# A change to a kernel

A Trainium2 kernel in Tile for eight cores. Each change is traced through the code before it is run; then its result is given, and at the end why.

## The inputs

From the reference program:

~~~python
D_MODEL = 1024
BATCH = 1
SEQ = 1024
DEPTH = 2
ALPHA = (2 * DEPTH) ** 0.25
BETA = (8 * DEPTH) ** -0.25
N_EVEN = (DEPTH + 1) // 2
N_ODD = DEPTH // 2
CHUNK = 128
A_WIDTH = D_MODEL // 2
A_GROUPS = 4
A_GROUP_DIM = A_WIDTH // A_GROUPS
B_HEADS = 8
B_KV_HEADS = 2
B_HEAD_DIM = (D_MODEL // 2) // B_HEADS
CMP_STRIDE = 16
CMP_BLOCK = 2 * CMP_STRIDE
SEL_BLOCK = 64
N_SELECT = 16
WINDOW = 512
Q_BLOCK = 128
N_BUCKETS = 32
MAX_DISTANCE = 1024
CONV_WIDTH = 31
FFN_HIDDEN = ((8 * D_MODEL // 3 + 255) // 256) * 256
PROJ_WIDTH = 2 * A_WIDTH + B_HEADS * B_HEAD_DIM + 6 * B_KV_HEADS * B_HEAD_DIM + 3 * B_HEADS
NEG_INF = -1e30
FORCE = 1e9
kernel_name = "hybrid_gmlp_nsa_conformer_deepnorm"
~~~

The reference program's inputs, by name, type and shape, before any split over the cores:

~~~text
x: bfloat16 [1, 1024, 1024]
rel_bias: bfloat16 [32, 8]
hyb_w_in: bfloat16 [1, 1024, 2328]
hyb_w_out: bfloat16 [1, 1024, 1024]
gmlp_ln_g: bfloat16 [1, 512]
gmlp_ln_b: bfloat16 [1, 512]
gmlp_w_s: bfloat16 [1, 4, 128, 128]
gmlp_b_s: bfloat16 [1, 4, 128]
cmp_pe_k: bfloat16 [1, 32, 64]
cmp_w1_k: bfloat16 [1, 2048, 64]
cmp_w2_k: bfloat16 [1, 64, 64]
cmp_pe_v: bfloat16 [1, 32, 64]
cmp_w1_v: bfloat16 [1, 2048, 64]
cmp_w2_v: bfloat16 [1, 64, 64]
conv_w_in: bfloat16 [1, 1024, 2048]
conv_b_in: bfloat16 [1, 2048]
conv_dw_w: bfloat16 [1, 31, 1024]
conv_dw_b: bfloat16 [1, 1024]
conv_ln_g: bfloat16 [1, 1024]
conv_ln_b: bfloat16 [1, 1024]
conv_w_out: bfloat16 [1, 1024, 1024]
conv_b_out: bfloat16 [1, 1024]
ffn_w_gate: bfloat16 [2, 1024, 2816]
ffn_w_up: bfloat16 [2, 1024, 2816]
ffn_w_down: bfloat16 [2, 2816, 1024]
norm_mix_g: bfloat16 [2, 1024]
norm_mix_b: bfloat16 [2, 1024]
norm_ffn_g: bfloat16 [2, 1024]
norm_ffn_b: bfloat16 [2, 1024]
~~~

## The kernel

This version passes the check below.

~~~python
import numpy as np
import ml_dtypes
import concourse.bass as bass
import concourse.tile as tile
from concourse import mybir
from concourse.masks import make_identity
AF = mybir.ActivationFunctionType
ALU = mybir.AluOpType
AX = mybir.AxisListType
BF = mybir.dt.bfloat16
F32 = mybir.dt.float32
P = 128
D = 1024
T = 1024
HID = 2816
ALPHA = 4 ** 0.25
EPS = 1e-5
MASK = -1e30
FLOOR = -1e29
BUCKET_START = [0, 1, 2, 3, 4, 5, 6, 7, 8, 9, 10, 11, 12, 13, 14, 15, 16, 21, 27, 35, 46, 59, 77, 99,
                128, 166, 216, 280, 363, 470, 609, 790]
WIN = 512
L_S = 1151
L_W = 767
L_C = 2016
OFF_G, OFF_W, OFF_C = 0, L_S, L_S + L_W
L_ALL = 8 * 512
def input_shard_spec():
    return {"rel_bias": (None, ("core_a", "core_b", "hbm"))}
def _one_hot():
    starts = np.array(BUCKET_START)
    oh = np.zeros((33, L_ALL), np.float32)
    def put(off, dists, limit=None):
        for n, d in enumerate(dists):
            if d < 0 or (limit is not None and d >= limit):
                oh[32, off + n] = 1.0
            else:
                oh[np.searchsorted(starts, d, side="right") - 1, off + n] = 1.0
    put(OFF_G, 1023 - np.arange(L_S))
    put(OFF_W, 639 - np.arange(L_W), WIN)
    put(OFF_C, 992 - np.arange(L_C))
    return oh.astype(ml_dtypes.bfloat16)
def kernel(tc, ins, outs):
    nc = tc.nc
    groups = [list(range(8))]
    pid = nc.partition_id()
    order = tc.manual_schedule()
    order.__enter__()
    x = ins["x"][0]
    w_in = ins["hyb_w_in"][0]
    oh_dram = nc.inline_tensor(_one_hot(), name="bucket_onehot")
    gtab = nc.dram_tensor("gtab", [8, 512], BF)
    const = tc.alloc_tile_pool(name="const", bufs=1)
    ring = tc.alloc_tile_pool(name="ring", bufs=9)
    work = tc.alloc_tile_pool(name="work", bufs=2)
    psA = tc.alloc_tile_pool(name="psA", bufs=4, space=bass.MemoryType.PSUM)
    psT = tc.alloc_tile_pool(name="psT", bufs=2, space=bass.MemoryType.PSUM)
    sync_dep = mybir.DependencyInfo(mybir.DependencyClass.Sync, mybir.DependencyReason.DATA)
    w_dmas, hold = [], []
    def wtile(src, kt, n, depth=3):
        t = ring.tile([P, kt, n], BF, name="wt", tag="wt")
        d = nc.sync.dma_start(t[:], src)
        for h in hold:
            tc.add_manual_dep(d.ins, h.name, sync_dep, reason="leave the queues to the exchange")
        hold.clear()
        if len(w_dmas) >= depth:
            tc.add_manual_dep(d.ins, w_dmas[-depth].ins.name, sync_dep, reason="bounded prefetch depth")
        w_dmas.append(d)
        return t
    ones = const.tile([P, 512], BF, name="ones")
    nc.vector.memset(ones[:], 1.0)
    ident = const.tile([P, P], BF, name="ident")
    make_identity(nc, ident[:])
    ident_a = const.tile([P, P], BF, name="ident_a")
    nc.vector.tensor_scalar(ident_a[:], ident[:], ALPHA, None, ALU.mult)
    flip = const.tile([P, P], BF, name="flip")
    nc.gpsimd.memset(flip[:], 0.0)
    nc.gpsimd.affine_select(out=flip[:], in_=flip[:], pattern=[[1, P]], compare_op=ALU.not_equal, fill=1.0, base=-127,
                            channel_multiplier=1)
    identf = const.tile([P, P], F32, name="identf")
    nc.vector.tensor_copy(identf[:], ident[:])
    mhalf = const.tile([P, 1], F32, name="mhalf")
    nc.gpsimd.memset(mhalf[:], -0.5)
    def rsqrt_to(out, var):
        tmp = work.tile([P, 1], F32, name="rs_tmp")
        nc.vector.tensor_scalar(tmp[:], var, EPS, None, ALU.add)
        nc.gpsimd.tensor_tensor(out, tmp[:], mhalf[:], ALU.pow)
    att = tc.alloc_tile_pool(name="att", bufs=1)
    psS = tc.alloc_tile_pool(name="psS", bufs=2, space=bass.MemoryType.PSUM)
    w_in_k = w_in.rearrange("(k p) n -> p k n", p=P)
    def cols(name, layer, lo, n):
        return ins[name][layer].rearrange("(k p) n -> p k n", p=P)[:, :, lo:lo + n]
    def keep_warm(n):
        ps = psA.tile([P, 512], F32, name="psa", tag="a")
        for _ in range(n):
            nc.tensor.matmul(ps[:], ones[:, 0:P], ones[:], start=True, stop=True)
    xo = att.tile([P, D], BF, name="xo")
    nc.sync.dma_start(xo[:], x[bass.ds(pid * P, P), :])
    w_qkv = [wtile(w_in_k[:, :, 1024:1536], 8, 512)]
    early = tc.alloc_tile_pool(name="early", bufs=1)
    oh = early.tile([33, L_ALL], BF, name="oh")
    nc.sync.dma_start(oh[:], oh_dram[:, :])
    tbl = att.tile([33, 1], BF, name="tbl")
    nc.vector.memset(tbl[32:33, :], MASK)
    nc.sync.dma_start(tbl[0:32, :], ins["rel_bias"][:, :])
    w_qkv += [wtile(w_in_k[:, :, lo:lo + n], 8, n) for lo, n in ((1536, 512), (2048, 280))]
    K_S, K_W, K_C, V_C, Q_, V_S, V_W, G_, BLK = 0, 64, 128, 192, 256, 320, 385, 450, 456
    send = att.tile([P, 8, BLK], BF, name="send")
    rcv = att.tile([P, 8, BLK], BF, name="rcv")
    q_s = att.tile([P, T], BF, name="q_s")
    q_w = att.tile([P, T], BF, name="q_w")
    kcT = att.tile([P, 63], BF, name="kcT")
    v_c = att.tile([63, 65], BF, name="v_c")
    nc.gpsimd.memset(send[:, :, V_S + 64:V_S + 65], 1.0)
    nc.gpsimd.memset(send[:, :, V_W + 64:BLK], 1.0)
    nc.gpsimd.memset(q_s[64:128, :], 0.0)
    nc.gpsimd.memset(q_w[0:64, :], 0.0)
    nc.gpsimd.memset(kcT[64:128, :], 0.0)
    nc.gpsimd.memset(v_c[:, 64:65], 1.0)
    pe = att.tile([32, 2, 64], BF, name="pe")
    nc.gpsimd.dma_start(pe[:, 0, :], ins["cmp_pe_k"][0])
    nc.gpsimd.dma_start(pe[:, 1, :], ins["cmp_pe_v"][0])
    w2 = att.tile([P, 64], BF, name="w2")
    nc.gpsimd.dma_start(w2[0:64, :], ins["cmp_w2_k"][0])
    nc.gpsimd.dma_start(w2[64:128, :], ins["cmp_w2_v"][0])
    brow = const.tile([P, 4 * D], BF, name="brow")
    nc.vector.memset(brow[:], 0.0)
    def transpose_into(dst, src, n):
        pt = psT.tile([P, 8, P], BF, name="pst", tag="t")
        for k in range(n):
            nc.tensor.transpose(pt[:, k, :], src[:, k * P:(k + 1) * P], ident[:])
        return nc.vector.tensor_copy(dst, pt[:, 0:n, :])
    xoT = const.tile([P, 8, P], BF, name="xoT")
    keep_warm(6)
    transpose_into(xoT[:], xo, 8)
    keep_warm(4)
    gs = [att.tile([P, 512], BF, name=f"gs{b}") for b in range(2)]
    ps = psA.tile([P, 512], F32, name="psa", tag="a")
    for k in range(8):
        nc.tensor.matmul(ps[:], xoT[:, k, :], w_qkv[0][:, k, :], start=(k == 0), stop=(k == 7))
    nc.vector.tensor_scalar(send[:, :, Q_:Q_ + 64], ps[:].rearrange("p (s d) -> p s d", s=8), 0.125, None, ALU.mult)
    for b in range(2):
        ps = psA.tile([P, 512], F32, name="psa", tag="a")
        for r in range(4):
            c = b * 4 + r
            nc.tensor.matmul(ps[32 * r:32 * r + 32, :], tbl[:].broadcast_to([33, 32]), oh[:, c * 512:(c + 1) * 512], start=True,
                             stop=True, tile_position=(0, 32 * r))
        (nc.scalar.copy if b else nc.vector.tensor_copy)(gs[b][:], ps[:])
    def kv_cols(w, los, width, dests, copy):
        ps = psA.tile([P, 512], F32, name="psa", tag="a")
        for j, lo in enumerate(los):
            for k in range(8):
                nc.tensor.matmul(ps[:, j * P:j * P + width], xoT[:, k, :], w[:, k, lo:lo + width], start=(k == 0), stop=(k == 7))
        for j, off in enumerate(dests):
            last = copy(send[:, :, off:off + 64].rearrange("p (g s) d -> p g s d", g=2),
                        ps[:, j * P:(j + 1) * P].rearrange("p (g d) -> p g d", g=2).unsqueeze(2).broadcast_to([P, 2, 4, 64]))
        return ps
    kv_cols(w_qkv[1], (0, 256), P, (K_C, K_S), nc.scalar.copy)
    kv_cols(w_qkv[1], (128, 384), P, (V_C, V_S), nc.vector.tensor_copy)
    kv_cols(w_qkv[2], (0,), P, (K_W,), nc.scalar.copy)
    ps = kv_cols(w_qkv[2], (128,), 152, (V_W,), nc.vector.tensor_copy)
    sent = nc.vector.tensor_copy(send[:, :, G_:G_ + 3], ps[:, 128:152].rearrange("p (s d) -> p s d", s=8))
    with tc.collective(replica_groups=groups, shared_outs=[rcv[:]], sems=1) as cc:
        (recv,) = cc.sems
        inc = cc.remote_dma_broadcast_einops(rcv[:], send[:], remote_sem=recv, rearrange="R p S f -> S p R f")
        cc.wait_inc(recv, inc, acquire=[rcv[:]])
    for b in range(2):
        nc.sync.dma_start(gtab[b * 4:b * 4 + 4, :], gs[b][0:P:32, :])
    w_uv = [None, None]
    w_uv[1] = wtile(w_in_k[:, :, 512:1024], 8, 512)
    gflat = gtab[:, :].flatten()
    def toeplitz(off, parts, step, n):
        a = gflat[off:off + n].unsqueeze(0).broadcast_to([parts, n])
        v = [list(p) for p in a.ap]
        v[0] = [step, parts]
        return bass.AP(tensor=a.tensor, offset=a.offset, ap=v)
    tab_s = att.tile([P, T], BF, name="tab_s")
    tab_w = att.tile([P, 640], BF, name="tab_w")
    tab_c = att.tile([P, T], BF, name="tab_c")
    nc.gpsimd.memset(tab_c[64:128, :], 0.0)
    nc.sync.dma_start(tab_s[:], toeplitz(OFF_G, P, 1, T))
    nc.sync.dma_start(tab_w[:], toeplitz(OFF_W, P, 1, 640))
    nc.sync.dma_start(tab_c[0:64, :], toeplitz(OFF_C, 64, 16, T))
    wsn = att.tile([P, 4, P], BF, name="wsn")
    nc.gpsimd.dma_start(wsn[:], ins["gmlp_w_s"][0].rearrange("g t s -> t g s"))
    prm = const.tile([P, P], BF, name="prm")
    rows = {}
    n_rows = 0
    for nm in ("gmlp_b_s", "norm_mix_g", "norm_mix_b", "norm_ffn_g", "norm_ffn_b", "conv_ln_g", "conv_ln_b"):
        ap = ins[nm][0] if nm == "gmlp_b_s" else ins[nm].rearrange("l (k p) -> (l k) p", p=P)
        for layer in range(ap.shape[0] // 8):
            rows[f"{nm}{layer}"] = n_rows + 8 * layer
        rows[nm] = n_rows
        nc.gpsimd.dma_start(prm[n_rows:n_rows + ap.shape[0], :], ap)
        n_rows += ap.shape[0]
    prmT = const.tile([P, P], F32, name="prmT")
    dwT = const.tile([P, 31, 8], F32, name="dwT")
    wsT = att.tile([P, 4, P], BF, name="wsT")
    kv_c = att.tile([P, T + 32], BF, name="kv_c")
    pt = psT.tile([P, 8, P], BF, name="pst", tag="t")
    nc.tensor.transpose(pt[:, 1, 0:32], pe[:].rearrange("p a b -> p (a b)"), ident[0:32, 0:32])
    nc.vector.tensor_copy(kv_c[:, T:T + 32], pt[:, 1, 0:32])
    def turn_small():
        pt = psS.tile([P, 8, P], BF, name="pst", tag="s")
        nc.tensor.transpose(pt[:, 0, 0:n_rows], prm[0:n_rows, :], ident[0:n_rows, 0:n_rows])
        for g in range(4):
            nc.tensor.transpose(pt[:, 4 + g, :], wsn[:, g, :], ident[:])
        nc.vector.tensor_copy(prmT[:, 0:n_rows], pt[:, 0, 0:n_rows])
        nc.vector.tensor_copy(wsT[:], pt[:, 4:8, :])
        nc.gpsimd.affine_select(out=wsT[:], in_=wsT[:], pattern=[[0, 4], [1, P]], compare_op=ALU.is_ge, fill=0.0, base=0,
                                channel_multiplier=-1)
    def gelu(out, src, n, bias=None):
        hz = work.tile([P, n], F32, name=f"hz_{n}")
        t = work.tile([P, n], F32, name=f"gt_{n}")
        if bias is None:
            nc.scalar.mul(hz[:], src, 0.5)
        else:
            nc.vector.tensor_scalar(hz[:], src, bias, 0.5, ALU.add, ALU.mult)
        nc.gpsimd.tensor_tensor(t[:], hz[:], hz[:], ALU.mult)
        nc.gpsimd.tensor_scalar(t[:], t[:], 4 * 0.044715, 1.0, ALU.mult, ALU.add)
        nc.gpsimd.tensor_tensor(t[:], t[:], hz[:], ALU.mult)
        yield
        nc.scalar.activation(t[:], t[:], AF.Tanh, scale=2 * 0.7978845608028654)
        nc.gpsimd.tensor_tensor(t[:], t[:], hz[:], ALU.mult)
        nc.gpsimd.tensor_tensor(out, t[:], hz[:], ALU.add)
        yield
    uv = [att.tile([P, 512], F32, name=f"uv{c}") for c in range(2)]
    def project_uv(c, ps=None):
        ps = ps or psT.tile([P, 512], F32, name="psu", tag="t")
        for k in range(8):
            nc.tensor.matmul(ps[:], xoT[:, k, :], w_uv[c][:, k, :], start=(k == 0), stop=(k == 7))
        return gelu(uv[c][:], ps[:], 512)
    act_v = project_uv(1)
    next(act_v)
    next(act_v)
    k_T = att.tile([P, T], BF, name="k_T")
    def queries(lo):
        pt = psT.tile([P, 4, P], BF, name="pst", tag="t")
        for i in range(4):
            nc.tensor.transpose(pt[0:64, i, :], rcv[:, lo + i, Q_:Q_ + 64], flip[:], tile_position=(0, 0))
        for i in range(4):
            nc.tensor.transpose(pt[64:128, i, :], rcv[:, lo + i, Q_:Q_ + 64], flip[:], tile_position=(0, 64))
        cs = slice(lo * P, lo * P + 512)
        nc.vector.tensor_copy(q_s[0:64, cs], pt[0:64].rearrange("p a b -> p (a b)"))
        nc.scalar.copy(q_w[64:128, cs], pt[64:128].rearrange("p a b -> p (a b)"))
    queries(4)
    for half, copy in ((0, nc.vector.tensor_copy), (1, nc.scalar.copy)):
        pt = psT.tile([P, 4, P], BF, name="pst", tag="t")
        for i in range(4):
            nc.tensor.transpose(pt[:, i, :], rcv[:, 4 * half + i, K_S:K_S + P], ident[:])
        copy(k_T[:, 512 * half:512 * half + 512], pt[:].rearrange("p a b -> p (a b)"))
    w1 = att.tile([P, 32, 64], BF, name="w1")
    w1_d = nc.sync.dma_start(w1[0:64], ins["cmp_w1_k"][0].rearrange("(l d) o -> d l o", d=64))
    tc.add_manual_dep(w1_d.ins, sent.ins.name, sync_dep, reason="leave the queues to the exchange")
    nc.sync.dma_start(w1[64:128], ins["cmp_w1_v"][0].rearrange("(l d) o -> d l o", d=64))
    w_uv[0] = wtile(w_in_k[:, :, 0:512], 8, 512)
    gln = att.tile([P, 2, 512], BF, name="gln")
    nc.sync.dma_start(gln[:, 0, :], ins["gmlp_ln_g"][0:1, :].broadcast_to([P, 512]))
    nc.sync.dma_start(gln[:, 1, :], ins["gmlp_ln_b"][0:1, :].broadcast_to([P, 512]))
    w_o = [wtile(cols("hyb_w_out", 0, c * 512, 512), 8, 512) for c in range(2)]
    chunks = [(c * 512, min(512, HID - c * 512)) for c in range(6)]
    o_all = const.tile([P, 8, 64], BF, name="o_all")
    early.release()
    prob = tc.alloc_tile_pool(name="prob", bufs=3)
    gate = att.tile([P, 8, 3], F32, name="gate")
    m_all = att.tile([P, 8, 2], F32, name="m_all")
    negm = att.tile([P, 8, 2], F32, name="negm")
    m_c = att.tile([P, 8], F32, name="m_c")
    BR = {"s": (0, q_s, tab_s, V_S), "w": (1, q_w, tab_w, V_W)}
    zs, prs, pTs = {}, {}, {}
    def extent(i, nm):
        lo = 0 if nm == "s" else max(0, i - 4)
        return lo, i + 1 - lo
    def logits(i):
        for nm, (b, qq, tab, _) in BR.items():
            j0, n = extent(i, nm)
            z = prob.tile([P, 8 if nm == "s" else 5, P], F32, name=f"z{nm}", tag=f"z{nm}")
            zf = z[:].rearrange("p a b -> p (a b)")
            off = (7 - i) * P if nm == "s" else (5 - n) * P
            for lo in range(0, n * P, 512):
                w = min(512, n * P - lo)
                ps = psA.tile([P, 512], F32, name="psa", tag="a")
                nc.tensor.matmul(ps[:, 0:w], qq[:, i * P:(i + 1) * P], k_T[:, j0 * P + lo:j0 * P + lo + w], start=True, stop=True)
                nc.vector.tensor_tensor_reduce(zf[:, lo:lo + w], ps[:, 0:w], tab[:, off + lo:off + lo + w], 1.0,
                                               m_all[:, i, b:b + 1] if lo else FLOOR, ALU.add, ALU.max, m_all[:, i, b:b + 1])
            zs[nm, i] = zf[:, 0:n * P]
        nc.vector.tensor_scalar(negm[:, i, :], m_all[:, i, :], -1.0, None, ALU.mult)
    def exponentials(i):
        for nm, (b, _, _, _) in BR.items():
            j0, n = extent(i, nm)
            pq = prob.tile([P, 8 if nm == "s" else 5, P], BF, name=f"p{nm}", tag=f"p{nm}")
            nc.scalar.activation(pq[:].rearrange("p a b -> p (a b)")[:, 0:n * P], zs.pop((nm, i)), AF.Exp, bias=negm[:, i, b:b + 1])
            prs[nm, i] = pq
    def turn(i):
        for nm in BR:
            j0, n = extent(i, nm)
            pt = psS.tile([P, 8, P], BF, name="ptp", tag="s")
            pq = prs.pop((nm, i))
            for j in range(n):
                nc.tensor.transpose(pt[:, j, :], pq[:, j, :], flip[:])
            pT = prob.tile([P, 8 if nm == "s" else 5, P], BF, name=f"t{nm}", tag=f"t{nm}")
            (nc.scalar.copy if nm == "s" else nc.vector.tensor_copy)(pT[:, 0:n, :], pt[:, 0:n, :])
            pTs[nm, i] = pT
    def weigh(i, po):
        for nm, (b, _, _, vo) in BR.items():
            j0, n = extent(i, nm)
            pT = pTs.pop((nm, i))
            for j in range(n):
                nc.tensor.matmul(po[:, i % 2, 1 + b, :], pT[:, j, :], rcv[:, j0 + j, vo:vo + 65], start=(j == 0), stop=(j == n - 1))
    def outputs(i0, po, add):
        for i in (i0, i0 + 1):
            nc.tensor.matmul(po[:, i % 2, 0, :], pcT[:, i, :], v_c[:], start=True, stop=True)
        den = work.tile([P, 2, 3], F32, name="den")
        nc.vector.tensor_scalar(den[:], po[:, :, :, 64], 1e-30, None, ALU.max)
        nc.vector.reciprocal(den[:], den[:])
        nc.vector.tensor_tensor(den[:], den[:], gate[:, i0:i0 + 2, :], ALU.mult)
        br = work.tile([P, 2, 3, 64], F32, name="br")
        nc.vector.tensor_tensor(br[:], po[:, :, :, 0:64], den[:].unsqueeze(3).broadcast_to([P, 2, 3, 64]), ALU.mult)
        add.tensor_tensor(br[:, :, 0, :], br[:, :, 0, :], br[:, :, 1, :], ALU.add)
        return add.tensor_tensor(o_all[:, i0:i0 + 2, :], br[:, :, 0, :], br[:, :, 2, :], ALU.add)
    logits(7)
    pt = psT.tile([P, 8, P], BF, name="pst", tag="t")
    for i in range(8):
        nc.tensor.transpose(pt[:, i, :], rcv[:, i, K_C:K_C + P], ident[:])
    nc.scalar.copy(kv_c[:, 0:T], pt[:].rearrange("p a b -> p (a b)"))
    logits(6)
    exponentials(7)
    ps = psT.tile([P, 512], F32, name="psu", tag="t")
    for l in range(32):
        for half in range(2):
            pr_ = slice(64 * half, 64 * half + 64)
            nc.tensor.matmul(ps[pr_, 0:65], w1[pr_, l, :], kv_c[pr_, l:l + 1025:16], start=(l == 0), stop=(l == 31),
                             tile_position=(64 * half, 64 * half))
    cb = att.tile([P, 1], F32, name="cb")
    h1 = att.tile([P, 63], BF, name="h1")
    pcmp = ps
    logits(5)
    exponentials(6)
    turn(7)
    nc.vector.tensor_copy(cb[:], pcmp[:, 64:65])
    act_h1 = gelu(h1[:], pcmp[:, 0:63], 63, cb[:])
    next(act_h1)
    nc.scalar.activation(gate[:], rcv[:, :, G_:G_ + 3], AF.Tanh, scale=0.5)
    nc.vector.tensor_scalar(gate[:], gate[:], 0.5, 0.5, ALU.mult, ALU.add)
    queries(0)
    next(act_h1)
    logits(4)
    exponentials(5)
    turn(6)
    po76 = psT.tile([P, 2, 3, 65], F32, name="po", tag="t")
    weigh(7, po76)
    ps = psT.tile([P, 512], F32, name="psu", tag="t")
    nc.tensor.matmul(ps[0:64, 0:63], w2[0:64, :], h1[0:64, :], start=True, stop=True)
    ps2 = psA.tile([P, 512], F32, name="psa", tag="a")
    nc.tensor.matmul(ps2[0:63, 0:64], h1[64:128, :], w2[64:128, :], start=True, stop=True)
    nc.vector.tensor_copy(kcT[0:64, :], ps[0:64, 0:63])
    nc.vector.tensor_copy(v_c[:, 0:64], ps2[0:63, 0:64])
    logits(3)
    exponentials(4)
    turn(5)
    weigh(6, po76)
    psc = psA.tile([P, 8, 64], F32, name="psa", tag="a")
    for i in range(8):
        nc.tensor.matmul(psc[:, i, 0:63], q_s[:, i * P:(i + 1) * P], kcT[:], start=True, stop=False)
        nc.tensor.matmul(psc[:, i, 0:63], tab_c[:, (7 - i) * P:(8 - i) * P], ident[:, 0:63], start=False, stop=True)
    logits(2)
    exponentials(3)
    turn(4)
    nc.vector.tensor_reduce(m_c[:], psc[:, :, 0:63], AX.X, ALU.max)
    nc.vector.tensor_scalar(m_c[:], m_c[:], FLOOR, -1.0, ALU.max, ALU.mult)
    zc = att.tile([P, 8, 63], F32, name="zcmp")
    nc.vector.tensor_tensor(zc[:], psc[:, :, 0:63], m_c[:].unsqueeze(2).broadcast_to([P, 8, 63]), ALU.add)
    po54 = psT.tile([P, 2, 3, 65], F32, name="po", tag="t")
    weigh(5, po54)
    st = work.tile([P, 6], F32, name="st1")
    mv = work.tile([P, 2], F32, name="mv")
    rs = work.tile([P, 1], F32, name="rs")
    nc.vector.bn_stats(st[:], uv[1][:])
    nc.vector.bn_aggr(mv[:], st[:])
    rsqrt_to(rs[:], mv[:, 1:2])
    ps_u = psA.tile([P, 512], F32, name="psa", tag="a")
    act_u = project_uv(0, ps_u)
    next(act_u)
    logits(1)
    exponentials(2)
    turn(3)
    pc = att.tile([P, 8, 64], BF, name="pc")
    nc.scalar.activation(pc[:, :, 0:63], zc[:], AF.Exp)
    vf = att.tile([P, 512], F32, name="vf")
    vz = att.tile([P, 512], BF, name="vz")
    nc.vector.tensor_scalar(vf[:], uv[1][:], mv[:, 0:1], rs[:], ALU.subtract, ALU.mult)
    nc.gpsimd.tensor_tensor(vf[:], vf[:], gln[:, 0, :], ALU.mult)
    nc.gpsimd.tensor_tensor(vz[:], vf[:], gln[:, 1, :], ALU.add)
    weigh(4, po54)
    turn_small()
    logits(0)
    exponentials(1)
    turn(2)
    pt = psS.tile([P, 8, P], BF, name="ptp", tag="s")
    for i in range(8):
        nc.tensor.transpose(pt[0:63, i, :], pc[:, i, 0:63], flip[:])
    pcT = att.tile([63, 8, P], BF, name="pcT")
    nc.scalar.copy(pcT[:], pt[0:63])
    next(act_u)
    outputs(6, po76, nc.gpsimd)
    po32 = psT.tile([P, 2, 3, 65], F32, name="po", tag="t")
    weigh(3, po32)
    exponentials(0)
    turn(1)
    outputs(4, po54, nc.gpsimd)
    weigh(2, po32)
    turn(0)
    outputs(2, po32, nc.vector)
    ps = psA.tile([P, 512], F32, name="psa", tag="a")
    for g in range(4):
        nc.tensor.matmul(ps[:, g * P:(g + 1) * P], wsT[:, g, :], vz[:, g * P:(g + 1) * P], start=True, stop=True)
    po10 = psT.tile([P, 2, 3, 65], F32, name="po", tag="t")
    weigh(1, po10)
    weigh(0, po10)
    o_done = outputs(0, po10, nc.vector)
    cat = att.tile([P, 512], BF, name="cat")
    r0 = rows["gmlp_b_s"]
    for g in range(4):
        gs_ = slice(g * P, (g + 1) * P)
        nc.vector.scalar_tensor_tensor(cat[:, gs_], ps[:, gs_], prmT[:, r0 + g:r0 + g + 1], uv[0][:, gs_], ALU.add, ALU.mult)
    keep_warm(6)
    catT = const.tile([P, 8, P], BF, name="catT")
    transpose_into(catT[:, 0:4, :], cat, 4)
    b_all = const.tile([P, 8, 64], BF, name="b_all")
    with tc.collective(replica_groups=groups, shared_outs=[b_all[:]], sems=1) as cc:
        (recv,) = cc.sems
        inc = cc.remote_dma_broadcast_einops(b_all[:], o_all[:], remote_sem=recv, rearrange="R p S f -> S p R f")
        cc.wait_inc(recv, inc, acquire=[b_all[:]])
    dwr = [const.tile([124, P], BF, name=f"dwr{i}") for i in range(2)]
    dw_rows = ins["conv_dw_w"][0].rearrange("t (k p) -> (t k) p", p=P)
    for i in range(2):
        nc.gpsimd.dma_start(dwr[i][:], dw_rows[i * 124:(i + 1) * 124, :])
    prob.release()
    psS.release()
    att.release()
    psY = tc.alloc_tile_pool(name="psY", bufs=1, space=bass.MemoryType.PSUM)
    lat = tc.alloc_tile_pool(name="lat", bufs=1)
    def new_y():
        return [psY.tile([P, 512], F32, name=f"y{h}", tag=f"y{h}") for h in range(2)]
    def residual(y, xTt):
        for k in range(8):
            nc.tensor.matmul(y[k // 4][:, k % 4 * P:k % 4 * P + P], xTt[:, k, :], ident_a[:], start=(k % 4 == 0), stop=False)
    def ln_stats(y):
        st = work.tile([P, 2, 6], F32, name="st2")
        mv = work.tile([P, 2], F32, name="mv")
        rs = work.tile([P, 1], F32, name="rs")
        for h in range(2):
            nc.vector.bn_stats(st[:, h, :], y[h][:])
        nc.vector.bn_aggr(mv[:], st[:])
        rsqrt_to(rs[:], mv[:, 1:2])
        return mv, rs
    def ln_T(y, g_row, b_row, func=None):
        mv, rs = ln_stats(y)
        nmr = work.tile([P, 1], F32, name="nmr")
        nc.vector.scalar_tensor_tensor(nmr[:], mv[:, 0:1], -1.0, rs[:], ALU.mult, ALU.mult)
        keep_warm(8)
        xn = [lat.tile([P, 512], F32, name=f"xn{h}", tag=f"xn{h}") for h in range(2)]
        xt = lat.tile([P, 8, P], BF, name="xt", tag="xt", bufs=2)
        nc.vector.tensor_scalar(xn[0][:], y[0][:], mv[:, 0:1], rs[:], ALU.subtract, ALU.mult)
        nc.scalar.activation(xn[1][:], y[1][:], AF.Identity, bias=nmr[:], scale=rs[:])
        g0, b0 = rows[g_row], rows[b_row]
        for h in range(2):
            pt = psT.tile([P, 4, P], F32, name="ptf", tag="t")
            for k in range(4):
                nc.tensor.transpose(pt[:, k, :], xn[h][:, k * P:(k + 1) * P], identf[:])
            for k in range(4 * h, 4 * h + 4):
                g, b = prmT[:, g0 + k:g0 + k + 1], prmT[:, b0 + k:b0 + k + 1]
                if func is not None and h == 0:
                    nc.scalar.activation(xt[:, k, :], pt[:, k % 4, :], func, bias=b, scale=g)
                elif func is not None:
                    nc.vector.tensor_scalar(xn[0][:, k % 4 * P:k % 4 * P + P], pt[:, k % 4, :], g, b, ALU.mult, ALU.add)
                elif h == 0:
                    nc.vector.scalar_tensor_tensor(xt[:, k, :], pt[:, k % 4, :], g, b.broadcast_to([P, P]), ALU.mult, ALU.add)
                else:
                    nc.scalar.activation(xt[:, k, :], pt[:, k % 4, :], AF.Identity, bias=b, scale=g)
            if func is not None and h == 1:
                nc.scalar.activation(xt[:, 4:8, :], xn[0][:].rearrange("p (k t) -> p k t", t=P), func)
        return xt
    def ffn(xt, layer, y, side=None):
        wd_src = ins["ffn_w_down"][layer].rearrange("(k p) n -> p k n", p=P)
        def down(c, hT, wd, kts):
            last = c == len(chunks) - 1
            for h, q in [(h, q) for h in range(2) for q in range(kts)] if last else [(h, q) for q in range(kts) for h in range(2)]:
                nc.tensor.matmul(y[h][:], hT[:, q, :], wd[:, q, h * 512:(h + 1) * 512],
                                 start=False, stop=(last and q == kts - 1))
        pend = None
        for c, (lo, n) in enumerate(chunks):
            kts = n // P
            wg = wtile(cols("ffn_w_gate", layer, lo, n), 8, n)
            if c == 1 and layer == 0:
                hold.append(o_done.ins)
            wu = wtile(cols("ffn_w_up", layer, lo, n), 8, n)
            wd = wtile(wd_src[:, c * 4:c * 4 + kts, :], kts, D)
            pg = psA.tile([P, 512], F32, name="psa", tag="a")
            pu = psA.tile([P, 512], F32, name="psa", tag="a")
            for ps, w in ((pg, wg), (pu, wu)):
                for q in range(kts):
                    for k in range(8):
                        nc.tensor.matmul(ps[:, q * P:(q + 1) * P], w[:, k, q * P:(q + 1) * P], xt[:, k, :], start=(k == 0),
                                         stop=(k == 7))
            if c == 0:
                residual(y, xt)
            sg = lat.tile([P, 512], F32, name="sg", tag="sg", bufs=2)
            nc.scalar.activation(sg[:, 0:n], pg[:, 0:n], AF.Silu)
            hT = lat.tile([P, 4, P], BF, name="hT", tag="hT", bufs=2)
            nc.vector.tensor_tensor(hT[:, 0:kts, :], sg[:, 0:n].rearrange("p (q t) -> p q t", t=P),
                                         pu[:, 0:n].rearrange("p (q t) -> p q t", t=P), ALU.mult)
            if side:
                side(c)
            if pend:
                down(*pend)
            pend = (c, hT, wd, kts)
        down(*pend)
    y = new_y()
    residual(y, xoT)
    for k0 in (0, 4):
        if k0:
            transpose_into(catT[:, 4:8, :], b_all[:].rearrange("p h d -> p (h d)"), 4)
        for h in range(2):
            for k in range(k0, k0 + 4):
                nc.tensor.matmul(y[h][:], catT[:, k, :], w_o[h][:, k, :], start=False, stop=(k == 7))
    x1 = ln_T(y, "norm_mix_g0", "norm_mix_b0")
    cv = tc.alloc_tile_pool(name="cv", bufs=1)
    diag = {ct: cv.tile([P, 31, P], BF, name=f"dg{ct}") for ct in range(1, 8)}
    dve_diag = [(ct, tp) for ct in (1, 2, 3, 4) for tp in range(31)]
    pool_diag = [(ct, tp) for ct in (5, 6, 7) for tp in range(0, 31, 4)]
    def make_diag(c):
        if c == 0:
            pt = psT.tile([P, 8, P], BF, name="pst", tag="t")
            for i in range(2):
                nc.tensor.transpose(pt[:, i, 0:124], dwr[i][:], ident[0:124, 0:124])
                nc.vector.tensor_scalar(dwT[:].rearrange("p t k -> p (t k)")[:, i * 124:(i + 1) * 124], pt[:, i, 0:124], 0.5, None,
                                        ALU.mult)
        for ct, tp in dve_diag[21 * c:21 * c + 21]:
            nc.vector.tensor_scalar(diag[ct][:, tp, :], ident[:], dwT[:, tp, ct:ct + 1], None, ALU.mult)
        if c == 0:
            for ct, tp in pool_diag:
                n = min(4, 31 - tp)
                nc.gpsimd.tensor_tensor(diag[ct][:, tp:tp + n, :], ident[:].unsqueeze(1).broadcast_to([P, n, P]),
                                            dwT[:, tp:tp + n, ct:ct + 1].broadcast_to([P, n, P]), ALU.mult)
    y = new_y()
    ffn(x1, 0, y, make_diag)
    for nm, o, n in (("conv_b_in", 0, 2 * D), ("conv_b_out", 2 * D, D), ("conv_dw_b", 3 * D, D)):
        nc.gpsimd.dma_start(brow[0:1, o:o + n], ins[nm][:, :])
    x2 = ln_T(y, "norm_ffn_g0", "norm_ffn_b0")
    w_ci = [wtile(cols("conv_w_in", 0, c * 512, 512), 8, 512) for c in (2, 0, 3, 1)]
    w_co = [wtile(cols("conv_w_out", 0, c * 512, 512), 8, 512) for c in range(2)]
    hp = cv.tile([P, 8, 160], BF, name="hp")
    acc = [cv.tile([P, P], F32, name=f"acc{n}") for n in range(1)]
    accb = [cv.tile([P, P], BF, name=f"accb{n}") for n in range(1)]
    yc = new_y()
    for c in range(2):
        c4 = slice(4 * c, 4 * c + 4)
        pg = psA.tile([P, 4, P], F32, name="psa", tag="a")
        pa = psA.tile([P, 4, P], F32, name="psa", tag="a")
        for ps, w, off in ((pg, w_ci[2 * c], 1024 + c * 512), (pa, w_ci[2 * c + 1], c * 512)):
            for q in range(4):
                nc.tensor.matmul(ps[:, q, :], brow[:, off + q * P:off + q * P + P], ones[:, 0:P], start=True, stop=False)
                for k in range(8):
                    nc.tensor.matmul(ps[:, q, :], w[:, k, q * P:(q + 1) * P], x2[:, k, :], start=False, stop=(k == 7))
        th = lat.tile([P, 4, P], F32, name="th", tag="sg", bufs=2)
        nc.scalar.activation(th[:], pg[:], AF.Tanh, scale=0.5)
        nc.vector.scalar_tensor_tensor(hp[:, c4, 32:160], th[:], 1.0, pa[:], ALU.add, ALU.mult)
        hsend = cv.tile([P, 4, 30], BF, name=f"hsend{c}")
        nc.vector.tensor_copy(hsend[:], hp[:, c4, 130:160])
        halo = cv.tile([P, 9, 4, 30], BF, name=f"halo{c}")
        nc.gpsimd.memset(halo[:, 0], 0.0)
        hflat = halo[:].rearrange("p r k t -> p r (k t)")[:, 1:9, :]
        with tc.collective(replica_groups=groups, shared_outs=[hflat], sems=1) as cc:
            (recv,) = cc.sems
            inc = cc.remote_dma_broadcast_einops(hflat, hsend[:].rearrange("p k t -> p (k t)"), remote_sem=recv,
                                                 repeat="R p f -> S p R f")
            cc.wait_inc(recv, inc, acquire=[hflat])
        hc = nc.gpsimd.tensor_copy(hp[:, c4, 2:32], halo[:, bass.ds(pid, 1), :, :].rearrange("p o k t -> p (o k) t"))
    hold.append(hc.ins)
    shares = [(0, range(0, 31))]
    for n, (ct, taps) in enumerate(shares):
        for tp in taps:
            h_, w_ = hp[:, ct, 2 + tp:130 + tp], dwT[:, tp, ct:ct + 1]
            if tp == taps[0]:
                nc.vector.tensor_scalar(acc[n][:], h_, w_, None, ALU.mult)
            else:
                nc.vector.scalar_tensor_tensor((accb if tp == taps[-1] else acc)[n][:], h_, w_, acc[n][:], ALU.mult, ALU.add)
    for h in range(2):
        nc.tensor.matmul(yc[h][:], ones[:, 0:P], brow[:, 3 * D + h * 512:3 * D + h * 512 + 512], start=True,
                         stop=False)
    for ct in (1, 2, 3, 4, 5, 6, 7):
        for tp in range(31):
            nc.tensor.matmul(yc[ct // 4][:, ct % 4 * P:ct % 4 * P + P], hp[:, ct, 2 + tp:130 + tp], diag[ct][:, tp, :], start=False,
                             stop=(ct == 7 and tp == 30))
    for n, (ct, _) in enumerate(shares):
        nc.tensor.matmul(yc[0][:, ct * P:(ct + 1) * P], accb[n][:], ident[:], start=False, stop=True)
    sT = ln_T(yc, "conv_ln_g0", "conv_ln_b0", AF.Silu)
    y = new_y()
    residual(y, x2)
    for h in range(2):
        nc.tensor.matmul(y[h][:], ones[:, 0:P], brow[:, 2 * D + h * 512:2 * D + h * 512 + 512], start=False,
                         stop=False)
    for h in range(2):
        for k in range(8):
            nc.tensor.matmul(y[h][:], sT[:, k, :], w_co[h][:, k, :], start=False, stop=(k == 7))
    x3 = ln_T(y, "norm_mix_g1", "norm_mix_b1")
    cv.release()
    fin = tc.alloc_tile_pool(name="fin", bufs=1)
    gbf = fin.tile([P, 2, D], BF, name="gbf")
    y = new_y()
    ffn(x3, 1, y)
    for j, nm in enumerate(("norm_ffn_g", "norm_ffn_b")):
        nc.sync.dma_start(gbf[:, j, :], ins[nm][1:2, :].broadcast_to([P, D]))
    mv, rs = ln_stats(y)
    zf = fin.tile([P, D], F32, name="zf")
    mine = fin.tile([P, D], BF, name="mine")
    every = fin.tile([P, 8, D], BF, name="every")
    for h in range(2):
        hs = slice(h * 512, h * 512 + 512)
        nc.vector.scalar_tensor_tensor(zf[:, hs], y[h][:], mv[:, 0:1], gbf[:, 0, hs], ALU.subtract, ALU.mult)
        nc.vector.scalar_tensor_tensor(mine[:, hs], zf[:, hs], rs[:], gbf[:, 1, hs], ALU.mult, ALU.add)
    with tc.collective(replica_groups=groups, shared_outs=[every[:]], sems=1) as cc:
        (recv,) = cc.sems
        inc = cc.remote_dma_broadcast_einops(every[:], mine[:], remote_sem=recv, repeat="R p f -> S p R f")
        cc.wait_inc(recv, inc, acquire=[every[:]])
    nc.sync.dma_start(outs[0][0].rearrange("(r p) f -> p r f", p=P), every[:])
    order.__exit__(None, None, None)
    for pl in (fin, lat, psY, psT, psA, work, ring, const):
        pl.release()
~~~

## The check

Each version is built for the chip and then run in the instruction-level simulator with its race detector on. The run must end, and the outputs must be finite and agree with the reference within bounds. A version can fail by a data race, a semaphore race, a deadlock, NaN or inf, wrong values, a read of memory that it has not written, or a refusal by the build. The simulator fills memory that was never written with NaN and refuses most reads of bytes that still belong to an earlier tile. Tile gives a tile its slot at its first write; tiles of one tag take their slots in the order in which the code first writes them, while other ready work may be reordered; a deadlock over slots is found when the kernel is built. The race detector takes semaphore waits and drains, with what follows from them, as order. Queue order serves between TensorE's matmuls and transposes, except in the row-tile case below; on another engine it does not order a compute instruction's write after an earlier compute instruction's read, whatever the distance. It also counts as data races, when nothing orders them, two engines on one PSUM bank and 32-partition quadrant, reads included; two matmuls from different row tiles of one tiling mode into one bank and quadrant; and two Pool instructions in which different Q7 cores both read or both write the same 16 partitions, the cores being counted from each operand's start partition. A wait on an engine's compute instruction covers its earlier compute instructions. Most reads of SBUF or PSUM bytes last written under another tensor's name are refused, padding included.

## Change 1, to the kernel above

~~~diff
--- before.py
+++ after.py
@@ -155,6 +155,7 @@
             last = copy(send[:, :, off:off + 64].rearrange("p (g s) d -> p g s d", g=2),
                         ps[:, j * P:(j + 1) * P].rearrange("p (g d) -> p g d", g=2).unsqueeze(2).broadcast_to([P, 2, 4, 64]))
         return ps
+    keep_warm(4)
     kv_cols(w_qkv[1], (0, 256), P, (K_C, K_S), nc.scalar.copy)
     kv_cols(w_qkv[1], (128, 384), P, (V_C, V_S), nc.vector.tensor_copy)
     kv_cols(w_qkv[2], (0,), P, (K_W,), nc.scalar.copy)
@@ -182,16 +183,15 @@
     nc.sync.dma_start(tab_w[:], toeplitz(OFF_W, P, 1, 640))
     nc.sync.dma_start(tab_c[0:64, :], toeplitz(OFF_C, 64, 16, T))
     wsn = att.tile([P, 4, P], BF, name="wsn")
-    nc.gpsimd.dma_start(wsn[:], ins["gmlp_w_s"][0].rearrange("g t s -> t g s"))
     prm = const.tile([P, P], BF, name="prm")
-    rows = {}
+    rows, prm_src = {}, []
     n_rows = 0
     for nm in ("gmlp_b_s", "norm_mix_g", "norm_mix_b", "norm_ffn_g", "norm_ffn_b", "conv_ln_g", "conv_ln_b"):
         ap = ins[nm][0] if nm == "gmlp_b_s" else ins[nm].rearrange("l (k p) -> (l k) p", p=P)
         for layer in range(ap.shape[0] // 8):
             rows[f"{nm}{layer}"] = n_rows + 8 * layer
         rows[nm] = n_rows
-        nc.gpsimd.dma_start(prm[n_rows:n_rows + ap.shape[0], :], ap)
+        prm_src.append((n_rows, ap))
         n_rows += ap.shape[0]
     prmT = const.tile([P, P], F32, name="prmT")
     dwT = const.tile([P, 31, 8], F32, name="dwT")
@@ -225,13 +225,12 @@
         nc.gpsimd.tensor_tensor(out, t[:], hz[:], ALU.add)
         yield
     uv = [att.tile([P, 512], F32, name=f"uv{c}") for c in range(2)]
-    def project_uv(c, ps=None):
+    def project_uv(c, ps=None, ks=range(8)):
         ps = ps or psT.tile([P, 512], F32, name="psu", tag="t")
-        for k in range(8):
+        for k in ks:
             nc.tensor.matmul(ps[:], xoT[:, k, :], w_uv[c][:, k, :], start=(k == 0), stop=(k == 7))
         return gelu(uv[c][:], ps[:], 512)
     act_v = project_uv(1)
-    next(act_v)
     next(act_v)
     k_T = att.tile([P, T], BF, name="k_T")
     def queries(lo):
@@ -257,6 +256,9 @@
     gln = att.tile([P, 2, 512], BF, name="gln")
     nc.sync.dma_start(gln[:, 0, :], ins["gmlp_ln_g"][0:1, :].broadcast_to([P, 512]))
     nc.sync.dma_start(gln[:, 1, :], ins["gmlp_ln_b"][0:1, :].broadcast_to([P, 512]))
+    nc.sync.dma_start(wsn[:], ins["gmlp_w_s"][0].rearrange("g t s -> t g s"))
+    for r, ap in prm_src:
+        nc.sync.dma_start(prm[r:r + ap.shape[0], :], ap)
     w_o = [wtile(cols("hyb_w_out", 0, c * 512, 512), 8, 512) for c in range(2)]
     chunks = [(c * 512, min(512, HID - c * 512)) for c in range(6)]
     o_all = const.tile([P, 8, 64], BF, name="o_all")
@@ -325,51 +327,59 @@
     nc.scalar.copy(kv_c[:, 0:T], pt[:].rearrange("p a b -> p (a b)"))
     logits(6)
     exponentials(7)
-    ps = psT.tile([P, 512], F32, name="psu", tag="t")
-    for l in range(32):
-        for half in range(2):
-            pr_ = slice(64 * half, 64 * half + 64)
-            nc.tensor.matmul(ps[pr_, 0:65], w1[pr_, l, :], kv_c[pr_, l:l + 1025:16], start=(l == 0), stop=(l == 31),
-                             tile_position=(64 * half, 64 * half))
+    pcmp = psT.tile([P, 512], F32, name="psu", tag="t")
+    def compress(ls):
+        for l in ls:
+            for half in range(2):
+                pr_ = slice(64 * half, 64 * half + 64)
+                nc.tensor.matmul(pcmp[pr_, 0:65], w1[pr_, l, :], kv_c[pr_, l:l + 1025:16], start=(l == 0), stop=(l == 31),
+                                 tile_position=(64 * half, 64 * half))
+    compress(range(0, 16))
     cb = att.tile([P, 1], F32, name="cb")
     h1 = att.tile([P, 63], BF, name="h1")
-    pcmp = ps
     logits(5)
     exponentials(6)
     turn(7)
+    next(act_v)
+    compress(range(16, 32))
     nc.vector.tensor_copy(cb[:], pcmp[:, 64:65])
     act_h1 = gelu(h1[:], pcmp[:, 0:63], 63, cb[:])
     next(act_h1)
     nc.scalar.activation(gate[:], rcv[:, :, G_:G_ + 3], AF.Tanh, scale=0.5)
-    nc.vector.tensor_scalar(gate[:], gate[:], 0.5, 0.5, ALU.mult, ALU.add)
     queries(0)
-    next(act_h1)
     logits(4)
     exponentials(5)
     turn(6)
+    nc.vector.tensor_scalar(gate[:], gate[:], 0.5, 0.5, ALU.mult, ALU.add)
+    next(act_h1)
     po76 = psT.tile([P, 2, 3, 65], F32, name="po", tag="t")
     weigh(7, po76)
+    ps_u = psA.tile([P, 512], F32, name="psa", tag="a")
+    project_uv(0, ps_u, range(4))
     ps = psT.tile([P, 512], F32, name="psu", tag="t")
     nc.tensor.matmul(ps[0:64, 0:63], w2[0:64, :], h1[0:64, :], start=True, stop=True)
-    ps2 = psA.tile([P, 512], F32, name="psa", tag="a")
-    nc.tensor.matmul(ps2[0:63, 0:64], h1[64:128, :], w2[64:128, :], start=True, stop=True)
+    nc.tensor.matmul(ps[0:63, 64:128], h1[64:128, :], w2[64:128, :], start=True, stop=True)
     nc.vector.tensor_copy(kcT[0:64, :], ps[0:64, 0:63])
-    nc.vector.tensor_copy(v_c[:, 0:64], ps2[0:63, 0:64])
+    nc.vector.tensor_copy(v_c[:, 0:64], ps[0:63, 64:128])
+    act_u = project_uv(0, ps_u, range(4, 8))
+    next(act_u)
     logits(3)
-    exponentials(4)
-    turn(5)
-    weigh(6, po76)
     psc = psA.tile([P, 8, 64], F32, name="psa", tag="a")
     for i in range(8):
         nc.tensor.matmul(psc[:, i, 0:63], q_s[:, i * P:(i + 1) * P], kcT[:], start=True, stop=False)
         nc.tensor.matmul(psc[:, i, 0:63], tab_c[:, (7 - i) * P:(8 - i) * P], ident[:, 0:63], start=False, stop=True)
-    logits(2)
-    exponentials(3)
-    turn(4)
+    exponentials(4)
+    turn(5)
     nc.vector.tensor_reduce(m_c[:], psc[:, :, 0:63], AX.X, ALU.max)
     nc.vector.tensor_scalar(m_c[:], m_c[:], FLOOR, -1.0, ALU.max, ALU.mult)
     zc = att.tile([P, 8, 63], F32, name="zcmp")
     nc.vector.tensor_tensor(zc[:], psc[:, :, 0:63], m_c[:].unsqueeze(2).broadcast_to([P, 8, 63]), ALU.add)
+    weigh(6, po76)
+    logits(2)
+    exponentials(3)
+    turn(4)
+    pc = att.tile([P, 8, 64], BF, name="pc")
+    nc.scalar.activation(pc[:, :, 0:63], zc[:], AF.Exp)
     po54 = psT.tile([P, 2, 3, 65], F32, name="po", tag="t")
     weigh(5, po54)
     st = work.tile([P, 6], F32, name="st1")
@@ -378,30 +388,25 @@
     nc.vector.bn_stats(st[:], uv[1][:])
     nc.vector.bn_aggr(mv[:], st[:])
     rsqrt_to(rs[:], mv[:, 1:2])
-    ps_u = psA.tile([P, 512], F32, name="psa", tag="a")
-    act_u = project_uv(0, ps_u)
-    next(act_u)
+    turn_small()
     logits(1)
     exponentials(2)
+    next(act_u)
     turn(3)
-    pc = att.tile([P, 8, 64], BF, name="pc")
-    nc.scalar.activation(pc[:, :, 0:63], zc[:], AF.Exp)
+    pt = psS.tile([P, 8, P], BF, name="ptp", tag="s")
+    for i in range(8):
+        nc.tensor.transpose(pt[0:63, i, :], pc[:, i, 0:63], flip[:])
+    pcT = att.tile([63, 8, P], BF, name="pcT")
+    nc.scalar.copy(pcT[:], pt[0:63])
     vf = att.tile([P, 512], F32, name="vf")
     vz = att.tile([P, 512], BF, name="vz")
     nc.vector.tensor_scalar(vf[:], uv[1][:], mv[:, 0:1], rs[:], ALU.subtract, ALU.mult)
     nc.gpsimd.tensor_tensor(vf[:], vf[:], gln[:, 0, :], ALU.mult)
     nc.gpsimd.tensor_tensor(vz[:], vf[:], gln[:, 1, :], ALU.add)
     weigh(4, po54)
-    turn_small()
     logits(0)
     exponentials(1)
     turn(2)
-    pt = psS.tile([P, 8, P], BF, name="ptp", tag="s")
-    for i in range(8):
-        nc.tensor.transpose(pt[0:63, i, :], pc[:, i, 0:63], flip[:])
-    pcT = att.tile([63, 8, P], BF, name="pcT")
-    nc.scalar.copy(pcT[:], pt[0:63])
-    next(act_u)
     outputs(6, po76, nc.gpsimd)
     po32 = psT.tile([P, 2, 3, 65], F32, name="po", tag="t")
     weigh(3, po32)
@@ -417,13 +422,15 @@
     po10 = psT.tile([P, 2, 3, 65], F32, name="po", tag="t")
     weigh(1, po10)
     weigh(0, po10)
-    o_done = outputs(0, po10, nc.vector)
     cat = att.tile([P, 512], BF, name="cat")
     r0 = rows["gmlp_b_s"]
     for g in range(4):
         gs_ = slice(g * P, (g + 1) * P)
-        nc.vector.scalar_tensor_tensor(cat[:, gs_], ps[:, gs_], prmT[:, r0 + g:r0 + g + 1], uv[0][:, gs_], ALU.add, ALU.mult)
-    keep_warm(6)
+        mixed = (cat[:, gs_], ps[:, gs_], prmT[:, r0 + g:r0 + g + 1], uv[0][:, gs_], ALU.add, ALU.mult)
+        if g == 2:
+            o_done = outputs(0, po10, nc.vector)
+        nc.vector.scalar_tensor_tensor(*mixed)
+    keep_warm(8)
     catT = const.tile([P, 8, P], BF, name="catT")
     transpose_into(catT[:, 0:4, :], cat, 4)
     b_all = const.tile([P, 8, 64], BF, name="b_all")
~~~

### Trace

1. Hunks in order.
   - (a) Adds `keep_warm(4)` before `kv_cols`: one psA tile, tag "a".
   - (b) Drops the `wsn` and `prm` DMAs from the Pool queue and fills `prm_src`.
   - (c) `project_uv` takes `ks`; one of the two early `next(act_v)` calls goes.
   - (d) Issues the `wsn` and `prm` DMAs on sync before `w_o`.
   - (e) Splits the compression into `compress(range(0, 16))` and `compress(range(16, 32))` on `pcmp` (psT "t").
   - (f) Moves the gate scaling, `next(act_v)` and `next(act_h1)` later, and splits `project_uv(0, ...)` over `ps_u`.
   - (g) Replaces the psA tile `ps2` by columns 64:128 of `ps`, so the two `w2` products share one psT tile.
   - (h) Moves `psc`, `m_c`, `zc`, `pc`, `turn_small`, `pcT` and `next(act_u)` earlier.
   - (i) Calls `outputs(0, ...)` inside the `cat` loop at g == 2; the `keep_warm` before `catT` goes from 6 to 8.

2. Hunk (a). `keep_warm` writes a fresh psA tile that nobody reads, with `start=True, stop=True` each time. The same ones-by-ones product stands earlier in the code. The tile has TensorE accesses only, so its release needs only those. Four slots exist; the `gs` tiles are read by copies that depend on nothing later. Nothing blocks.

3. Hunks (b) and (d): who writes `wsn` and `prm` before they are read? The only reader is `turn_small`, now called after `rsqrt_to(rs[:], mv[:, 1:2])`, far below the new DMAs. Rows: `gmlp_b_s` gives 4 (the g loop reads four columns from `r0`), the four norm tables 16 each, the two conv tables 8 each, so n_rows = 4 + 64 + 16 = 84. The read `prm[0:n_rows, :]` covers exactly the rows written, and each `ap` is stored with its own row start, so the deferred loop does not capture a stale value. `rows` is filled at the old place. The DMAs are plain copies and legal on sync. No wait of theirs depends on a later sync DMA. Closed.

4. Hunk (c) and the generators. `next(act_v)` first runs `nc.scalar.mul(hz[:], src, 0.5)` and the three Pool ops up to the first yield. The second call, after `turn(7)`, does Tanh and writes `uv[1]`. The reader is `nc.vector.bn_stats(st[:], uv[1][:])`, later in the text, so `uv[1]` is written. For `act_u`, the call `project_uv(0, ps_u, range(4))` makes a generator that is never started, so it emits the matmuls k = 0..3 alone, with start at k = 0. The second call emits k = 4..7 with stop at 7 and returns the generator used. `ps_u` is passed, so no new tile is taken. Its second `next` precedes the `cat` loop that reads `uv[0]`. The tag `hz_512` has two buffers and two users. Closed.

5. Hunk (e): does splitting the accumulation in `pcmp` break it? Between l = 15 and l = 16 the TensorE work goes to psA (`logits(5)`) and psS (`turn(7)`), hence other banks, so no `first_mm` clears the bits of `pcmp`. Half 0 writes partitions 0-63 and half 1 writes 64-127: l = 0 starts each half, clearing only its own quadrants. Different row tiles, but separate quadrants. The reads of `pcmp` follow `compress(range(16, 32))`. Closed.

6. psT slots, two of them, first writes in order from `pcmp` to `po32`: `pcmp`, the two-part `pt` of `queries(0)`, `po76`, `ps`, `po54`, `po32`. `pcmp` is freed by `cb` and `act_h1`'s first step, both before `po76`. `ps` is freed by its two copies, before `po54`. `po76` is freed by `outputs(6, ...)`, ahead of `po32`. The order holds with no tile waiting for a later one.

7. psA slots, four. `ps_u` is held from its first matmul to `next(act_u)`, which comes before `logits(3)`. `psc` is held until `zc`, with no psA tile first written in between; `logits(2)` comes after. No cycle.

8. Hunk (g). The lines are `nc.tensor.matmul(ps[0:64, 0:63], w2[0:64, :], h1[0:64, :], start=True, stop=True)` and `nc.tensor.matmul(ps[0:63, 64:128], h1[64:128, :], w2[64:128, :], start=True, stop=True)`. The first has its operands on SBUF partitions 0-63: K = 64, M = 64, row position 0, column position 0. The second has operands on partitions 64-127: K = 64, M = 63, row position 64, column position 0. Output partitions: 0-63 and 0-62, so both touch quadrants 0 and 1. Bank: `ps` is one [P, 512] fp32 tile, exactly one 2 KiB bank; columns 0-62 and 64-127 lie in it.
   The values are not at risk from flags: the second `start=True` clears bits, not data, and each product is one matmul.
   Is anything ordering the two writes? Both wait for `h1`, which is finished before either; no instruction of another engine stands between them, and the first copy, `nc.vector.tensor_copy(kcT[0:64, :], ps[0:64, 0:63])`, comes after both. The two are adjacent on TensorE. The Trainium skill's PSUM page says two TensorE writes from different row tiles of one tiling mode into one bank and quadrant collide and that software must synchronise them. Tile leaves a TensorE pair to queue order. The check names this pair as a data race. In the earlier code `ps2` was a separate psA tile, hence a separate bank. So the pair is unordered in the same bank and quadrants, on any schedule.

9. Hunk (f), the rest. `gate` is scaled before `outputs(6, ...)` reads it. `h1` is written by `next(act_h1)` before the `w2` matmuls. `kcT` and `v_c` are copied before `psc` and before `outputs`.

10. Hunk (h). `psc` reads `kcT` written just above, and `q_s[0:64]` columns 0-511 come from `queries(0)`, columns 512-1023 from `queries(4)`. `zc` precedes the Exp that fills `pc[:, :, 0:63]`; the transposes read exactly these 63 columns. `pcT` precedes `outputs(6, ...)`. `turn_small` takes a psS slot whose vector copies depend only on its transposes and the DMAs of hunk (d). `wsT` and `prmT` come before their uses. Closed.

11. Hunk (i). At g == 2 `outputs(0, po10, nc.vector)` runs before the third `cat` op; it reads `po10`, complete after `weigh(0, po10)`. `o_done` is bound before `hold.append(o_done.ins)`. `cat` is filled for all four g before its transposes. Closed.

12. Weighing: everything but hunk (g) closes. The two `w2` products at row positions 0 and 64, written into columns 0:63 and 64:128 of one bank over partitions 0-63 with nothing between them, form an unordered cross-row-tile pair that is certain on every schedule. The build has no printed rule against it, and the numbers would come out right if the writes landed. The forecast is that the race detector stops this version at that pair.

Verdict before the run: it fails with a data race (chance of passing: 6 in 100).

### Result

The version failed with a data race.

~~~text
concourse.bass_interp.WorkerRaceCondition: Worker process crashed during simulation: 1 (exit code 1), 2 (exit code 1), 3 (exit code 1), 4 (exit code 1), 5 (exit code 1), 6 (exit code 1), 7 (exit code 1), 8 (exit code 1)
Worker 1 raised bass_rust.PsumBankConflict: PSUM bank conflict (core 0): PE WRITE(psu_615) and the earlier PE WRITE(psu_615) both use PSUM bank 5, partitions 0-31, and nothing orders them: the earlier instruction is PE instruction #500 and engine PE is only synchronized with PE instructions through #454. PSUM collision: two Tensor Engine matmuls from different row tiles (stationary operands at SBUF partitions 0 and 64, tiling mode 64x64) write the same PSUM bank quadrant (partitions 0-63 and 0-62) without ordering. The PE array runs different row tiles of one tiling mode concurrently; on trn2  [cut]
Prior Instruction I-616 :  PE Matmult wait:S[Pool_88]>=22 out=[dt.float32@psu_615_set:[[512, 64], [1, 63]]] in=[dt.bfloat16@h1_462_set:[[63, 64], [1, 63]], dt.bfloat16@w2_173_set:[[64, 64], [1, 64]]] start_tensor_calc=True stop_tensor_calc=True tile_size=(64, 64) tile_position=(0, 0) ldweights=False  update:S[PE_88]++1 layer=timed_kernel
Current Instruction I-617 :  PE Matmult wait:S[DMASW3_88]>=16 out=[dt.float32@psu_615_set+64:[[512, 63], [1, 64]]] in=[dt.bfloat16@w2_173_set+4096:[[64, 64], [1, 64]], dt.bfloat16@h1_462_set+4032:[[63, 64], [1, 63]]] start_tensor_calc=True stop_tensor_calc=True tile_size=(64, 64) tile_position=(64, 0) ldweights=False  update:S[PE_88]++1 layer=timed_kernel
Prior Instruction Traceback:
File "kernel.py", line 360, in kernel
nc.tensor.matmul(ps[0:64, 0:63], w2[0:64, :], h1[0:64, :], start=True, stop=True)
~~~

## Trying a fix

Step 8 found it: I-616 and I-617 are the two `w2` products, row positions 0 and 64, in bank 5, and PE #500 is synchronized only through #454. A repair can separate the banks; a psA tile does so without a third psT slot. No other printed pair repeats the slip.

~~~diff
--- before.py
+++ after.py
@@ -359,7 +359,8 @@
     ps = psT.tile([P, 512], F32, name="psu", tag="t")
     nc.tensor.matmul(ps[0:64, 0:63], w2[0:64, :], h1[0:64, :], start=True, stop=True)
-    nc.tensor.matmul(ps[0:63, 64:128], h1[64:128, :], w2[64:128, :], start=True, stop=True)
+    ps2 = psA.tile([P, 512], F32, name="psa", tag="a")
+    nc.tensor.matmul(ps2[0:63, 0:64], h1[64:128, :], w2[64:128, :], start=True, stop=True)
     nc.vector.tensor_copy(kcT[0:64, :], ps[0:64, 0:63])
-    nc.vector.tensor_copy(v_c[:, 0:64], ps[0:63, 64:128])
+    nc.vector.tensor_copy(v_c[:, 0:64], ps2[0:63, 0:64])
     act_u = project_uv(0, ps_u, range(4, 8))
     next(act_u)
~~~

Two live tiles never share a bank, so the products at row positions 0 and 64 no longer meet. The new risk is the psA count: `ps_u` and `ps2` take two of four slots, and `v_c`'s copy frees `ps2` before `logits(3)` needs more, so no cycle forms. Everything after PE #500 has not been simulated yet; the moved `psc`, `turn_small` and `pcT` could still hide a second fault, though the trace closes them. Chance of passing: 90 in 100.

The patched version passed the check.

The patched version passed in the simulator; it was not run on a chip. Separate banks cure the fault, since the two products then need no order between them, and give up hunk (g)'s shared psT tile. The cause misreads "PE #500 is synchronized only through #454": #500 is the earlier matmul, and engine PE is synchronized through #454. Likely, placing the `kcT` copy between the products would also order them and keep one bank. No hunk was tested alone.

## Why change 1 failed

The deciding rule stands in the check and on the Trainium skill's PSUM page: queue order does not serve between TensorE writes from different row tiles of one tiling mode into one bank and quadrant, and software has to order them. Disjoint columns do not help. Before the change `ps2` was a psA tile, live together with the psT tile `ps`, so the two products had different banks. The hazard is real on the chip: that page gives error 1004, measured for such writes at 4 or more fp32 columns per matmul, and these have 63 and 64.

On a chip. This kernel: not run.

The trace in hindsight. The forecast was right, and step 8 decided it.

Step 7 holds on recount: between `psc` and `zc` run `exponentials(4)`, `turn(5)` and the two operations that make `m_c`, and none of them writes a psA tile; the sole reader of `ps_u` is `nc.scalar.mul(hz[:], src, 0.5)` in the first `next(act_u)`.

Two clauses are false, without weight for the verdict. Step 11 calls `po10` complete after `weigh(0, po10)`, but `outputs(0, po10, nc.vector)` itself first writes the compressed branch with `nc.tensor.matmul(po[:, i % 2, 0, :], pcT[:, i, :], v_c[:], start=True, stop=True)` and only then reads the tile. Step 2 says that copies read the `gs` tiles, but `gs` are SBUF tiles which those copies write; what they read are the psA tiles `ps`. Step 4 is also incomplete: besides `bn_stats`, the `tensor_scalar` that writes `vf` reads `uv[1]`, and it too comes after the write.

The patched version keeps every other printed part of the change, and its pass bears out the other hunks taken together, not each alone.

To carry over. When a change puts two matmul outputs into one PSUM tile, compare the start partitions of their operands as well as the output columns: different row tiles of one tiling mode writing a common bank and quadrant need a wait or an explicit drain between them, or separate banks or quadrants.
